# A change to a kernel

A Trainium2 kernel in raw Bass. Each change is traced through the code before it is run; then its result is given, and at the end why.

## The inputs

From the reference program:

~~~python
D_MODEL = 1024
BATCH = 1
SEQ = 256
DEPTH = 2
GRID_W = 64
CTX_LEN = 256
EPS = 1e-6
NEG_INF = -1e30
D_A = 1024
K_A = 3
N_HEADS = 8
N_KV = 2
HEAD_DIM = 128
GROUP = N_HEADS // N_KV
Q_W = N_HEADS * HEAD_DIM
KV_W = N_KV * HEAD_DIM
WINDOW = 128
BLOCK = 128
ROPE_THETA = 10000.0
D_C = 1024
K_C = 4
LRU_BLOCKS = 8
LRU_BS = D_C // LRU_BLOCKS
LRU_C = 8.0
D_D = 1024
K_D = 31
N_BRANCH = 4
D_FF = -(-8 * D_MODEL // (3 * 256)) * 256
SPLIT_SIZES = (D_A, D_A, D_A, Q_W, KV_W, KV_W, D_C, D_C, D_D, D_D, N_BRANCH * D_MODEL)
N_IN = 3 * D_A + Q_W + 2 * KV_W + 2 * D_C + 2 * D_D + N_BRANCH * D_MODEL
kernel_name = 'hybrid_parallel_dit_block'
_drawn_inputs = setup_inputs
def setup_inputs(seed: int = 0) -> dict:
    key = jax.random.key(seed)
    ks = iter(jax.random.split(key, 40))
    f32 = jnp.float32
    def nrm(shape, scale):
        return jax.random.normal(next(ks), shape, f32) * scale
    u = jax.random.uniform(next(ks), (DEPTH, 2, D_C), f32, 0.9, 0.999)
    s = u ** (1.0 / LRU_C)
    lam = jnp.log(s) - jnp.log1p(-s)
    return {
        'x': nrm((BATCH, SEQ, D_MODEL), 1.0),
        'c': nrm((BATCH, D_MODEL), 1.0),
        'ctx': nrm((BATCH, CTX_LEN, D_MODEL), 1.0),
        'c_ctx': nrm((D_MODEL,), 1.0),
        'w_mod': nrm((DEPTH, D_MODEL, 6 * D_MODEL), 0.5 * D_MODEL ** -0.5),
        'b_mod': nrm((DEPTH, 6 * D_MODEL), 0.02),
        'g_mix': 1.0 + nrm((DEPTH, D_MODEL), 0.02),
        'w_in': nrm((DEPTH, D_MODEL, N_IN), D_MODEL ** -0.5),
        'conv_a': nrm((DEPTH, K_A, D_A), K_A ** -0.5),
        'sink': nrm((DEPTH, N_HEADS), 0.5),
        'conv_c': nrm((DEPTH, K_C, D_C), K_C ** -0.5),
        'conv_c_b': nrm((DEPTH, D_C), 0.02),
        'lru_wa': nrm((DEPTH, 2, LRU_BLOCKS, LRU_BS, LRU_BS), LRU_BS ** -0.5),
        'lru_ba': nrm((DEPTH, 2, D_C), 0.02),
        'lru_wx': nrm((DEPTH, 2, LRU_BLOCKS, LRU_BS, LRU_BS), LRU_BS ** -0.5),
        'lru_bx': nrm((DEPTH, 2, D_C), 0.02),
        'lru_lam': lam,
        'conv_d': nrm((DEPTH, K_D, D_D), K_D ** -0.5),
        'conv_d_b': nrm((DEPTH, D_D), 0.02),
        'ln_d_g': 1.0 + nrm((DEPTH, D_D), 0.02),
        'ln_d_b': nrm((DEPTH, D_D), 0.02),
        'w_a_out': nrm((DEPTH, D_A, D_MODEL), D_A ** -0.5),
        'w_b_out': nrm((DEPTH, Q_W, D_MODEL), Q_W ** -0.5),
        'w_c_out': nrm((DEPTH, D_C, D_MODEL), D_C ** -0.5),
        'w_d_out': nrm((DEPTH, D_D, D_MODEL), D_D ** -0.5),
        'w_out': nrm((DEPTH, D_MODEL, D_MODEL), D_MODEL ** -0.5),
        'g_ffn': 1.0 + nrm((DEPTH, D_MODEL), 0.02),
        'w_ffn_in': nrm((DEPTH, D_MODEL, 2 * D_FF), D_MODEL ** -0.5),
        'w_ffn_out': nrm((DEPTH, D_FF, D_MODEL), D_FF ** -0.5),
        'g_final': 1.0 + nrm((D_MODEL,), 0.02),
    }
def setup_inputs(seed=0):
    import zlib
    import numpy as np
    out = dict(_drawn_inputs(seed))
    spreads = {}
    factors = {'g_mix': 3.714,
     'sink': 8.0,
     'lru_ba': 48.656,
     'lru_bx': 37.798,
     'conv_d_b': 38.489,
     'ln_d_g': 64.0,
     'ln_d_b': 64.0,
     'g_ffn': 7.502,
     'g_final': 8.419,
     'conv_c_b': 3.563}
    for name, (base, spread) in spreads.items():
        noise = np.random.default_rng([zlib.crc32(name.encode()), seed]).standard_normal(out[name].shape)
        drawn = base * np.exp(spread * noise) if base else spread * noise
        out[name] = jnp.asarray(drawn.astype(out[name].dtype))
    for name, factor in factors.items():
        out[name] = (out[name] * factor).astype(out[name].dtype)
    return out
~~~

## The kernel

This version passes the check below. Parts that the changes do not touch are left out, as marked.

~~~python
from contextlib import ExitStack
import numpy as np
import concourse.bass as bass
from concourse import mybir
P = 128
F32 = mybir.dt.float32
F32R = mybir.dt.float32r
ALU = mybir.AluOpType
ACT = mybir.ActivationFunctionType
AX = mybir.AxisListType
ds = bass.ds
DEPTH = 2
D = 1024
KC = D // P
NX = 256
NC = 256
NT = NX + NC
HEADS, KVH, HD = 8, 2, 128
# ... lines 19 to 26 left out
SLAB = KC * 2 * P
HALF = SLAB // 2
NMOD = 6 * KC // 2
MOD_FIRST = 2 * KC // 2
MOD_IN = {(0, "d_out"): (2, MOD_FIRST // 2, 2), (0, "w_out"): (2, MOD_FIRST // 2 + 4, 0), (0, "ff_in0"): (2, NMOD // 2, 0),
          (0, "ff_in1"): (1, NMOD // 2 + KC, 0)}
CONV_SHARES = {"c_out": (5, 5, 5, 5, 5, 5, 5, 3), "b_out": (4, 5, 5, 5, 5, 5, 5, 5), "a_cu": (4,) * 8, "a_b": (4, 4, 4, 3)}
CONV_EARLY = sum(CONV_SHARES["c_out"])
# ... lines 35 to 37 left out
    taps.insert(CONV_EARLY, (0, TAPS_D - 1))
    return taps
def conv_taps(stage, n):
    first = 0
    for name, shares in CONV_SHARES.items():
        if name == stage:
            first += sum(shares[:n])
# ... lines 45 to 51 stand in the diff
_cols, _at = {}, 0
for _name, _n in (("b_mod", 48), ("g_mix", 8), ("g_ffn", 8), ("conv_a", 24), ("conv_c", 32), ("conv_c_b", 8),
                  ("ba", 16), ("bx", 16), ("lam", 16), ("conv_d", 248), ("conv_d_b", 8), ("ln_g", 8), ("ln_b", 8),
                  ("g_final", 8), ("sink", 8)):
    _cols[_name] = _at
    _at += _n
NPRM = _at
STAGES = [("c_in", 8), ("kv", 2), ("q", 4), ("d_in", 8), ("c_out", 8), ("b_out", 8), ("a_cu", 8), ("a_b", 4),
          ("a_out", 8), ("d_out", 8), ("w_out", 4)]
# ... lines 61 to 63 left out
def pair_base(layer, stage):
    n = layer * LAYER_SLABS
    for name, k in STAGES:
        if name == stage:
            return n // 2
        n += k
    raise KeyError(stage)
# ... lines 71 to 79 left out
def build(nc, stream, modw, lruw, xT, cT, prm, rope, consts, outT):
    with ExitStack() as ctx:
# ... lines 82 to 85 left out
        X = sb("X", KC * NT)
        HH = sb("HH", KC * NT, F32R)
        HL = sb("HL", KC * NT, F32R)
        ZH = sb("ZH", KC * NT, F32R)
        ZL = sb("ZL", KC * NT, F32R)
        S = sb("S", KC * NT)
        G = sb("G", KC * GW)
        CD = sb("CD", KC * NT)
        PADA = sb("PADA", 2 * GW)
        RAW = sb("RAW", 2 * SLAB)
        WH = sb("WH", 2 * SLAB, F32R)
        WL = sb("WL", 2 * SLAB, F32R)
        TMP = sb("TMP", 7 * NT)
        PRM = sb("PRM", DEPTH * NPRM)
# ... lines 100 to 104 left out
        SILC = sb("SILC", 32 * KC)
# ... lines 106 to 112 left out
        PS = ctx.enter_context(nc.psum_tensor("PS", [P, 8, 512], F32))
        HB = LT[:, 32:64]
        EPSC, EPS4 = EPST[:, 0:1], EPST[:, 1:2]
        IDENT, ONES, ROT = CST[:, 0:P], CST[:, P:2 * P], CST[:, 2 * P:3 * P]
# ... lines 117 to 119 left out
        def tmp(i, a=0, b=NT):
            return TMP[:, i * NT + a:i * NT + b]
        KT = [tmp(0), tmp(1)]
        VT = [[TMP[:, (2 + c // 2) * NT + (c % 2) * 256 + kv * P:(2 + c // 2) * NT + (c % 2) * 256 + kv * P + P]
               for c in range(4)] for kv in range(KVH)]
        PR = [tmp(4), PADA[:, 0:NT]]
        PT = [tmp(5), PADA[:, NT:2 * NT]]
        QS = [[S[:, (2 + s) * NT + q * P:(2 + s) * NT + q * P + P] for q in range(4)] for s in range(2)]
# ... lines 128 to 137 left out
        def row(t, j, w=NT, a=0):
            return t[:, j * NT + a:j * NT + a + w] if isinstance(j, int) else t[:, ds(j * NT + a, w)]
# ... lines 140 to 143 left out
        def bank(b, w=NT, a=0):
            return PS[:, b, a:a + w]
# ... lines 146 to 153 left out
        hi_done = [sem(f"hi_done{s}") for s in range(2)]
        lo_done = [sem(f"lo_done{s}") for s in range(2)]
# ... lines 156 to 230 left out
        L = []
# ... lines 232 to 235 left out
        def all_out(e, l, stage):
            for s in range(2):
                e.wait_ge(slab_out[s], pair_base(l, stage) + 1)
        def read(e, l, stage):
            for s in range(2):
                e.wait_ge(tile_done[s], 2 * pair_base(l, stage))
        def out_of(e, l, stage, n):
            e.wait_ge(slab_out[n % 2], pair_base(l, stage) + n // 2 + 2)
# ... lines 244 to 248 left out
        def _(sp):
            def load(n, s):
                sp.dma_start(RAW[:, s * SLAB:(s + 1) * SLAB], slab_of(stream, n)).then_inc(raw_loaded[s], 16)
            def load_mod(n, s):
                sp.dma_start(CD[:, s * SLAB:(s + 1) * SLAB], slab_of(modw, n)).then_inc(mod_loaded[s], 16)
# ... lines 254 to 256 left out
            for j in range(2):
                part = slice(j * KC // 2 * NT, (j + 1) * KC // 2 * NT)
                sp.dma_start(X[:, part], xT[:, part]).then_inc(x_loaded[j], 16)
# ... lines 260 to 272 left out
            for l in range(DEPTH):
# ... lines 274 to 276 left out
                def loads(first, end, mods=0, use=0):
                    cuts = [pair_base(l, name) - 1 for name in ("d_in", "c_out", "b_out")]
                    edges = [first] + [x for x in cuts if first < x < end] + [end]
                    for lo, hi in zip(edges, edges[1:]):
                        moved = 8 if cuts[0] <= lo < cuts[1] else -8 if cuts[1] <= lo < cuts[2] else 0
                        with sp.Fori(lo, hi) as i:
                            for s in range(2):
                                sp.wait_ge(lo_done[s], 2 * (i + 1))
                                load(2 * i + (2 + s + moved), s)
                                for r in range(mods):
                                    slot = r if mods == 2 else s
                                    u = i + (use - first) if mods == 1 else 2 * i + (use - 2 * first + s)
                                    sp.wait_ge(mod_used[slot], u)
                                    load_mod(2 * u + slot, slot)
                at = pair_base(l, "c_in")
                for name in [k for ll, k in MOD_IN if ll == l]:
                    mods, use, skip = MOD_IN[l, name]
                    end = pair_base(l, name) + dict(STAGES)[name] // 2
                    start = pair_base(l, name) + skip
# ... lines 296 to 299 left out
                    loads(start, end, mods, use)
                    at = end
                loads(at, (l + 1) * LAYER_SLABS // 2 - (l == DEPTH - 1))
            sp.wait_ge(fin_v, 1 + KC)
            sp.dma_start(outT, CD[:, 0:KC * NX]).then_inc(out_stored, 16)
            sp.wait_ge(out_stored, 16)
        @block.gpsimd
        def _(pool):
            def low(m, s, h):
                pool.wait_ge(hi_done[s], 2 * m + (h + 1))
# ... lines 310 to 318 stand in the diff
                    first, halves = pair_base(l, name) + 1, 0 if name == "c_in" else 2 if l == 0 or name in POOL_WHOLE else 1
                    if halves == runs[-1][2]:
                        first = runs.pop()[0]
# ... lines 322 to 337 stand in the diff
                return nc.tensor.matmul(out, lhs, rhs, start=start, stop=stop)
            def begin(m, s, halves=2):
                pe.wait_ge(lo_done[s], 2 * m + halves)
                pe.wait_ge(slab_out[s], m + 1)
            def second_half(m, s):
                pe.wait_ge(lo_done[s], 2 * m + 2)
            def in_order(l, name, first):
                i = [x for x, _ in STAGES].index(name)
                if first:
                    l, name = (l, STAGES[i - 1][0]) if i else (l - 1, STAGES[-1][0])
                return l <= 0 or name in POOL_WHOLE
            def products(s, t, z, w, k, nk=KC):
                zh, zl = z
                out = bank(2 * s + t, w)
                a = s * SLAB + k * 2 * P + t * P
                wh, wl = WH[:, a:a + P], WL[:, a:a + P]
# ... lines 354 to 356 left out
            def slab(m, s, ops, nk=KC, before=None, mods=(), ready=None, order=(0, 1), halves=2):
                begin(m, s, halves)
                if ready is not None:
                    for k in range(nk):
                        pe.wait_ge(ready[0], (k + 1) * ready[1])
                        if k == KC // 2 and halves == 1:
                            second_half(m, s)
                        for t, (z, w) in enumerate(ops):
                            last = products(s, t, z, w, k, nk)
                            if k == nk - 1:
                                last.then_inc(tile_done[s], 1)
# ... lines 368 to 371 left out
                for j, t in enumerate(order):
                    z, w = ops[t]
                    for k in range(nk):
                        if before is not None and z is Z and (t == 0 or ops[0][0] is not Z):
                            before(k)
                        if j == 0 and k == KC // 2 and halves == 1:
                            second_half(m, s)
                        last = products(s, t, z, w, k, nk)
                    last.then_inc(tile_done[s], 1)
                    for slot, u in mods:
                        (mod_products, mod_columns)[j](slot, u)
            def stage(l, name, ops, nk=KC, before=None, pairs=None, ready=None):
                b = pair_base(l, name)
                first, end = pairs or (0, dict(STAGES)[name] // 2)
                mods, use, skip = MOD_IN.get((l, name), (0, 0, 0))
                def pair(i, start):
                    for s in range(2):
# ... lines 389 to 392 left out
                        slab(i + b, s, ops, nk, before if start == 0 else None, slots, ready if start == 0 and s == 0 else None,
                             halves=1 if in_order(l, name, start == 0) else 2)
                if first == 0:
                    pair(0, 0)
                    first = 1
                for lo, hi in [(first, skip), (skip, end)] if skip > first else [(first, end)]:
# ... lines 399 to 401 left out
            def mod_rows_of(slot, w):
                for k in range(KC):
                    g = k % 4
                    last = nc.tensor.matmul(PS[32 * g:32 * g + 32, 5 + slot, 0:2 * P], SILC[:, 32 * k:32 * k + 32],
                                            w[:, k * 2 * P:(k + 1) * 2 * P], start=k < 4, stop=k >= 4,
                                            tile_position=(0, 32 * g))
                last.then_inc(mod_used[slot], 1)
# ... lines 409 to 411 left out
            def mod_columns(slot, u):
                pe.wait_ge(mod_copied[slot], u + 1)
                at = 8 * u + (4 * slot - mod_base[0])
                for t in range(2):
                    last = mm(PS[:, 4, ds(at + 2 * t, 2)] if not isinstance(at, int) else PS[:, 4, at + 2 * t:at + 2 * t + 2],
                              MROW[slot][:, t * P:(t + 1) * P], SEL, True, True)
                last.then_inc(mod_cols, 1)
            H, Z = (HH, HL), (ZH, ZL)
            mod_base = [0]
            pe.wait_ge(par_loaded, 32)
            def square_sums(l, nm, w, tiles_):
                for k in tiles_:
                    pe.wait_ge(L[l][nm + "_a"].sem if l < DEPTH else fin_a, k + 1)
                    last = mm(bank(7, w), ONES, row(S, k, w), k == 0, k == KC - 1)
                return last
            def stage_and_sums(l, name, nk, before, after, nm, w, wo):
                b = pair_base(l, name)
                for n in range(4):
# ... lines 430 to 432 left out
                    slab(i + b, s, [(Z, wo), (Z, wo)], nk, before if n == 0 else None, slots,
                         halves=1 if in_order(l, name, i == 0) else 2)
                pe.wait_ge(L[after][nm + "_s"].sem if after < DEPTH else fin_s, KC - 3)
                mm(bank(7, w), ONES, row(S, 0, w), True, False)
                square_sums(after, nm, w, range(KC - 2, KC)).then_inc(L[after][nm + "_p"].sem if after < DEPTH else fin_p, 1)
            def squares(l, nm, w):
                for k in range(KC):
                    pe.wait_ge(L[l][nm + "_a"].sem, k + 1)
                    last = mm(bank(7, w), ONES, row(S, k, w), k == 0, k == KC - 1)
                last.then_inc(L[l][nm + "_p"].sem, 1)
# ... lines 443 to 454 left out
            for l in range(DEPTH):
# ... lines 456 to 461 left out
                def gates(n):
# ... lines 463 to 465 left out
                    for g in range(4):
                        last = mm(bank(4 + g), CD[:, n * NT + g * P:n * NT + (g + 1) * P], tmp(n % 2), True, True)
                    last.then_inc(a["ci_p"].sem, 1)
# ... lines 469 to 484 left out
                for c in range(NT // P):
                    out = PS[:, 2 + c // 2, (c % 2) * 2 * P:(c % 2 + 1) * 2 * P]
                    for k in range(KC):
# ... lines 488 to 491 left out
                        last = mm(out, HL[:, h0:h0 + P], WH[:, w0:w0 + 2 * P], False, k == KC - 1)
                    if c % 2:
                        last.then_inc(tile_done[1], 1)
# ... lines 495 to 505 left out
                def scores(n, u, kv, s):
                    if u == 0:
                        pe.wait_ge(a["di_qs"].sem, n + 1)
                    if u < 2:
                        last = mm(bank(4 + u), QS[s][u], KT[kv], True, True)
                    else:
                        for q in range(2):
                            last = mm(bank(6, NC, q * NC), QS[s][2 + q],
                                      KT[kv][:, NX:NT], True, True)
                    last.then_inc(a["di_s"].sem, 1)
                def turn(n, u):
                    pe.wait_ge(dv.sem, dv.at(n, f"q{u}"))
                    for q in range(4):
                        last = nc.tensor.transpose(bank(4 + u, P, q * P), PR[u % 2][:, q * P:(q + 1) * P], IDENT)
                    last.then_inc(dp.sem, 1)
                def weigh(n, u, kv):
                    pe.wait_ge(da.sem, da.at(n, f"t{u}"))
                    if u < 2:
                        for q in range(4):
                            last = mm(bank(7, P, u * P), VT[kv][q], PT[u][:, q * P:(q + 1) * P], q == 0, q == 3)
                    else:
                        for q in range(2):
                            for r in range(2):
                                last = mm(bank(7, P, NX + q * P), VT[kv][2 + r],
                                          PT[0][:, (2 * q + r) * P:(2 * q + r + 1) * P], r == 0, r == 1)
                    last.then_inc(dp.sem, 1)
                for n in range(HEADS):
                    kv, s = n // (HEADS // KVH), n % 2
# ... lines 534 to 542 left out
                    for x, steps in parts + [("", 2 * KC)]:
                        for done in range(done, steps):
# ... lines 545 to 547 left out
                            last = products(s, t, H, W, k)
                            if k == KC - 1:
                                last.then_inc(tile_done[s], 1)
# ... lines 551 to 556 left out
                stage(l, "c_out", [(H, W), (Z, W)], before=lambda k: pe.wait_ge(a["ci_l"].sem, k + 1), pairs=(0, 3))
# ... lines 558 to 560 left out
                stage(l, "b_out", [(H, W), (Z, W)], before=lambda k: pe.wait_ge(a["bz_l"].sem, a["bz_l"].at(k, "z")))
# ... lines 562 to 567 left out
                for k in range(KC):
                    last = mm(bank(4, W), ONES, row(CD, k, W), k == 0, k == KC - 1)
                last.then_inc(lp.sem, 1)
                stage(l, "a_out", [(H, W), (Z, W)], pairs=(1, 2))
                pe.wait_ge(la.sem, la.at(0, f"q{KC - 1}"))
                for k in range(KC):
                    last = mm(seqs(bank(5, W), seqs_of(l)), ONES, padded(k, seqs_of(l)), k == 0, k == KC - 1)
                last.then_inc(lp.sem, 1)
# ... lines 576 to 583 left out
                stage_and_sums(l, "w_out", KC, lambda k: pe.wait_ge(a["ws_v"].sem, k + 1), l, "n2", W, W)
# ... lines 585 to 593 left out
        def _(act):
            def fn(out, in_, f, **kw):
                return nc.scalar.activation(out, in_, f, **kw)
            def high(m, s):
                act.wait_ge(raw_loaded[s], 16 * m + 16)
                for h in range(2):
                    x = slice(s * SLAB + h * HALF, s * SLAB + (h + 1) * HALF)
                    fn(WH[:, x], RAW[:, x], ACT.Copy).then_inc(hi_done[s], 1)
# ... lines 602 to 612 left out
            def stage(l, name, body, high_first=True, some=None):
                b, pairs = pair_base(l, name), dict(STAGES)[name] // 2
                last = (l, name) == (DEPTH - 1, STAGES[-1][0])
# ... lines 616 to 629 left out
                lo, hi = some or (0, pairs - last)
                for start, end in [(lo, skip), (skip, hi)] if skip > lo else [(lo, hi)]:
                    with act.Fori(start, end) as i:
                        for s in range(2):
                            one(i, s, start=start)
                if last:
                    for s in range(2):
                        one(pairs - 1, s, more=False)
            def norm_squares(l, nm, w, tiles_):
                for k in tiles_:
                    fn(row(S, k, w) if k else bank(7, w), row(X, k, w), ACT.Square)\
                        .then_inc(L[l][nm + "_a"].sem if l < DEPTH else fin_a, 1)
            def stage_and_squares(l, name, after, nm, w):
                b, end = pair_base(l, name), (l, name) == (DEPTH - 1, STAGES[-1][0])
                mods, use, skip = MOD_IN.get((l, name), (0, 0, 0))
                table(ACT.Sqrt)
                for n in range(4):
# ... lines 647 to 649 left out
                    if n < (2 if end else 3):
                        tiles(i + b, s)
                        high(i + b + 1, s)
                    first = L[l][residual_of(name) + "_v"]
                    act.wait_ge(first.sem, first.at(n, "x0"))
# ... lines 655 to 657 left out
            def norm_root(l, nm, c_all):
                na, np_ = L[l][nm + "_a"].sem, L[l][nm + "_p"].sem
                act.wait_ge(np_, 1)
                fn(tmp(0, 0, c_all * NX), bank(7, c_all * NX), ACT.Sqrt, scale=1.0 / D, bias=EPSC).then_inc(na, 1)
            def norm_high(l, nm, shift, c_all):
                na, nv = L[l][nm + "_a"].sem, L[l][nm + "_v"].sem
# ... lines 664 to 670 stand in the diff
                    act.wait_ge(L[l - 1]["lam_v"].sem, len(L[l - 1]["lam_v"].names))
                ls = L[l]["lam_a"].sem
                fn(LT[:, 0:16], par(l, "lam", 0, 16), ACT.Abs).then_inc(ls, 1)
                act.wait_ge(ls, 1)
                fn(LT[:, 16:32], LT[:, 0:16], ACT.Exp, scale=-1.0).then_inc(ls, 1)
            act.wait_ge(in_loaded, 16)
            fn(SG[:, :], CIN[:, :], ACT.Sigmoid).then_inc(sigmoid_c, 1)
            for k in range(KC):
                act.wait_ge(x_loaded[k // (KC // 2)], 16)
                fn(row(S, k), row(X, k), ACT.Square).then_inc(L[0]["n1_a"].sem, 1)
# ... lines 681 to 689 left out
            for l in range(DEPTH):
# ... lines 691 to 693 left out
                if l > 0:
                    norm_root(l, "n1", 2)
                    high(pair_base(l, "c_in"), 1)
# ... lines 697 to 701 left out
                b = pair_base(l, "c_in")
# ... lines 703 to 791 left out
                def stage_q(n, s):
                    fn(row(S, 2 + s, W), row(CD, n, W), ACT.Copy).then_inc(a["di_qs"].sem, 1)
                def d_in(n, s, m, more=True):
# ... lines 795 to 852 left out
                def a_cu(n, s, m):
# ... lines 854 to 857 left out
                    if l:
                        fn(row(S, n, W, NX), bank(6 + s, W), ACT.Copy).then_inc(sa.sem, 1)
                stage(l, "a_cu", a_cu)
                def a_b(n, s, m):
# ... lines 862 to 886 left out
                for s in range(2):
# ... lines 888 to 890 left out
                    if s:
                        act.wait_ge(tile_done[s], 2 * b + 1)
                        for k in range(KC - 1):
                            out_of(act, l, "d_out", k)
                            fn(row(ZH, k, W), row(S, k, W), ACT.Copy).then_inc(a["ws_a"].sem, 1)
# ... lines 896 to 903 left out
                fn(row(ZH, KC - 1, W), row(S, KC - 1, W), ACT.Copy).then_inc(a["ws_a"].sem, 1)
# ... lines 905 to 925 left out
        def _(dve):
            V = nc.vector
            def tt(out, x, y, op):
                return V.tensor_tensor(out, x, y, op)
            def stt(out, x, sc, y, op0, op1):
                return V.scalar_tensor_tensor(out, x, sc, y, op0, op1)
            def ts(out, x, s1, s2, op0, op1=None):
                return V.tensor_scalar(out, x, s1, s2, op0, op1) if op1 is not None else V.tensor_scalar(out, x, s1, None, op0)
            MUL, ADD, SUB, MAX = ALU.mult, ALU.add, ALU.subtract, ALU.max
            def stage(l, name, body, some=None):
                b, pairs = pair_base(l, name), dict(STAGES)[name] // 2
                last = (l, name) == (DEPTH - 1, STAGES[-1][0])
# ... lines 938 to 948 left out
            def low(m, s):
                dve.wait_ge(hi_done[s], 2 * m + 2)
                x = slice(s * SLAB + HALF, (s + 1) * SLAB)
                tt(WL[:, x], RAW[:, x], WH[:, x].bitcast(F32), SUB).then_inc(lo_done[s], 1)
            def z_low(n, w, src):
                return tt(row(ZL, n, w), src, row(ZH, n, w).bitcast(F32), SUB)
            def decay_rates(l):
# ... lines 956 to 961 left out
                V.reciprocal(z, k0).then_inc(lv.sem, 1)
                dve.wait_ge(lv.sem, lv.at(0, "inv"))
                tt(z, z, y, MUL).then_inc(lv.sem, 1)
                dve.wait_ge(lv.sem, lv.at(0, "z"))
                tt(z2, z, z, MUL).then_inc(lv.sem, 1)
                dve.wait_ge(lv.sem, lv.at(0, "z2"))
                ts(k0, z2, 1.0 / 15, None, MUL).then_inc(lv.sem, 1)
                for j in range(6, 0, -1):
                    dve.wait_ge(lv.sem, lv.at(0, f"p{j}"))
                    stt(k0, k0, 1.0 / (2 * j + 1), z2, ADD, MUL).then_inc(lv.sem, 1)
                dve.wait_ge(lv.sem, lv.at(0, "p0"))
                stt(k0, k0, 1.0, z, ADD, MUL).then_inc(lv.sem, 1)
                dve.wait_ge(lv.sem, lv.at(0, "log"))
                stt(k0, k0, 2.0, pos, MUL, ADD).then_inc(lv.sem, 1)
# ... lines 976 to 980 left out
            V.memset(EPSC, EPS).then_inc(eps_set, 1)
            V.memset(EPS4, 4 * EPS).then_inc(eps_set, 1)
            V.memset(SILC[:, :], 0.0).then_inc(eps_set, 1)
            dve.wait_ge(eps_set, 3)
            dve.wait_ge(sigmoid_c, 1)
            tt(SILC[:, :].rearrange("p (k c) -> p k c", c=32)[:, :, 0:2], CIN[:, :].rearrange("p (k c) -> p k c", c=2),
               SG[:, :].rearrange("p (k c) -> p k c", c=2), MUL).then_inc(silu_c, 1)
            dve.wait_ge(par_loaded, 32)
            for l in range(DEPTH):
# ... lines 990 to 995 left out
                def modulation(lo, hi, cols, names, which, g, off):
                    dve.wait_ge(mod_cols, cols)
                    for c in range(2):
                        tt(MOD[:, c * 48 + lo:c * 48 + hi], PS[:, 4, 0:96].rearrange("p (n c) -> p c n", c=2)[:, c, lo:hi],
                           par(l, "b_mod", lo, hi - lo), ADD).then_inc(mv.sem, 1)
                    dve.wait_ge(mv.sem, mv.at(0, names[0]))
                    for c in range(2 if names[1] else 0):
                        stt(AMP[:, (2 * which + c) * KC:(2 * which + c + 1) * KC],
                            MOD[:, c * 48 + off:c * 48 + off + KC], 1.0, par(l, g, 0, KC), ADD, MUL).then_inc(mv.sem, 1)
                    if names[1]:
                        dve.wait_ge(mv.sem, mv.at(0, names[1]))
                ts(BD2[:, :], par(l, "conv_d_b", 0, KC), 2.0, None, MUL).then_inc(mv.sem, 1)
# ... lines 1008 to 1014 stand in the diff
                        dve.wait_ge(x_loaded[s], 16)
                    inverse_root("n1", 2)
                    for s in range(2):
                        dve.wait_ge(mod_used[s], 2)
                    rows = G[:, :].rearrange("p (k n) -> p k n", n=GW)
                    V.memset(rows[:, :, 0:PAD], 0.0).then_inc(slab_out[0], 1)
                    V.memset(rows[:, :, PAD + NX:PAD + NX + 2 * PAD], 0.0)
                    V.memset(rows[:, :, GW - PAD:GW], 0.0).then_inc(slab_out[1], 1)
                modulation(0, 16, MOD_FIRST if l == 0 else (l + 1) * NMOD, ("m1", "a1"), 0, "g_mix", 8)
                if l > 0:
                    modulation(16, 32, (l + 1) * NMOD, ("m3", None), 1, "g_ffn", 32)
                    modulation(32, 48, (l + 1) * NMOD, ("m5", "a3"), 1, "g_ffn", 32)
                def norm(nm, which, shift, c_all):
# ... lines 1028 to 1040 stand in the diff
                    for k in range(KC):
                        if k + 1 < KC:
                            scaled(k + 1)
# ... lines 1044 to 1057 stand in the diff
                        src, w = src_at(k - taps // 2), par(l, name, n + 8 * k)
                        if k == 0 and first_bias is not None:
                            ins = ts(o, src, w, first_bias, MUL, ADD)
                        elif k == 0:
                            ins = ts(o, src, w, None, MUL)
                        else:
                            ins = stt(o, src, w, o, MUL, ADD)
# ... lines 1065 to 1068 left out
                def lows(n):
                    s, m = n % 2, b + n // 2
                    for h in range(2):
                        dve.wait_ge(hi_done[s], 2 * m + (h + 1))
                        x = slice(s * SLAB + h * HALF, s * SLAB + (h + 1) * HALF)
                        tt(WL[:, x], RAW[:, x], WH[:, x].bitcast(F32), SUB).then_inc(lo_done[s], 1)
                def front(n):
# ... lines 1076 to 1087 left out
                    stt(padded(n, C), seqs(tmp(4, 0, W), C), 1.0 / GELU_A, seqs(bank(2 * s + 1, W), C), ADD, MUL).then_inc(fv.sem, 1)
                def gelu(n):
                    s = n % 2
                    dve.wait_ge(fa.sem, fa.at(n, "th"))
                    stt(padded(n, C), seqs(tmp(4, 0, W), C), 1.0, seqs(bank(2 * s + 1, W), C), ADD, MUL).then_inc(slab_out[s], 1)
                def weights(n):
                    for d in range(2):
                        dve.wait_ge(aa.sem, aa.at(n, f"i{d}"))
                        u, i = tmp(n % 2), lru(n, 2 * d + 1)
                        stt(seqs(i, 2), seqs(i, 2), 1.0, seqs(u, 2) if d else ctx_first(u), ADD, MUL).then_inc(av.sem, 1)
                def rests(n):
                    for d in range(2):
                        dve.wait_ge(aa.sem, aa.at(n, f"e{d}"))
                        stt(lru(n, 2 * d), lru(n, 2 * d), 1.0, lru(n, 4 + d), ADD, MUL).then_inc(av.sem, 1)
                def scans(n):
                    for d in range(2):
                        dve.wait_ge(a["ci_s"].sem, a["ci_s"].at(n, f"s{d}"))
                        tt(lru(n, 2 * d + 1), lru(n, 2 * d + 1), lru(n, 2 * d), MUL).then_inc(ar.sem, 1)
                    for d in range(2):
# ... lines 1107 to 1110 left out
                        V.tensor_tensor_scan(h, c, x, 0.0, MUL, ADD).then_inc(ar.sem, 1)
                def outputs(n):
                    dve.wait_ge(ar.sem, ar.at(n, "h1"))
                    tt(seqs(lru(n, 0, W), C), ctx_first(lru(n, 4))[:, 0:C], seqs(lru(n, 5, W), C), ADD).then_inc(ar.sem, 1)
                    dve.wait_ge(ar.sem, ar.at(n, "rec"))
                    dve.wait_ge(slab_out[n % 2], b + n // 2 + 2)
                    stt(seqs(lru(n, 5, W), C), seqs(lru(n, 0, W), C), 0.25, padded(n, C), MUL, MUL).then_inc(ar.sem, 1)
# ... lines 1118 to 1142 left out
                def gated(which, first=False, at=0):
                    def body(n, s, m):
                        sa = a[which + "_a"]
                        dve.wait_ge(sa.sem, sa.at(n, "sg"))
                        if first:
                            tt(row(S, n, W), tmp(at + s, 0, W), bank(2 * s + 1, W), MUL).then_inc(slab_out[s], 1)
                        else:
                            sv = a[which + "_v"]
                            dve.wait_ge(slab_out[1 - s], m + (1 + s))
                            tt(bank(7, W), tmp(s, 0, W), bank(2 * s + 1, W), MUL).then_inc(sv.sem, 1)
                            dve.wait_ge(sv.sem, sv.at(n, "t"))
                            tt(row(S, n, W), row(S, n, W), bank(7, W), ADD).then_inc(slab_out[s], 1)
                    return body
                def rotated(sa, sv, sp_, n, s, out):
                    for t in range(2):
                        dve.wait_ge(sa.sem, sa.at(n, f"x{t}" if "x0" in sa.names else f"c{t}"))
                        tt(out(t), bank(2 * s + t, NX), COS, MUL).then_inc(*((slab_out[s], 1) if t else (sv.sem, 1)))
                    turned(sv, sp_, n, s, out)
                def turned(sv, sp_, n, s, out):
                    for t in range(2):
                        dve.wait_ge(sp_.sem, sp_.at(n, f"r{t}"))
                        tt(bank(4 + 2 * s + t, NX), bank(4 + 2 * s + t, NX), SIN, MUL).then_inc(sv.sem, 1)
                        dve.wait_ge(sv.sem, sv.at(n, f"b{t}"))
                        tt(out(t), out(t), bank(4 + 2 * s + t, NX), ADD).then_inc(sv.sem, 1)
                b = pair_base(l, "kv")
                kv = a["kv_v"]
                dve.wait_ge(rope_loaded, 16)
                for t in range(2):
# ... lines 1171 to 1174 left out
                    tt(KT[t][:, 0:NX], KR[t][:, 0:NX], COS, MUL).then_inc(kv.sem, 1)
# ... lines 1176 to 1179 left out
                V.tensor_copy(tmp(3), bank(3)).then_inc(slab_out[1], 1)
# ... lines 1181 to 1185 left out
                def d_in_slab(n, s, m):
# ... lines 1187 to 1218 left out
                    stt(padded(n, C), padded(n, C), 1.0, seqs(bank(2 * s, W), C), ADD, MUL).then_inc(slab_out[s], 1)
# ... lines 1220 to 1242 left out
                    conv_d(conv_taps("c_out", n))
# ... lines 1244 to 1252 left out
                for n in range(KC):
                    s, m, taps = n % 2, b + n // 2, conv_taps("b_out", n)
# ... lines 1255 to 1260 left out
                    tt(part, tmp(s, 0, W), bank(2 * s + 1, W), MUL).then_inc(slab_out[s], 1)
                    conv_d(taps[-1:])
                    dve.wait_ge(slab_out[s], m + 2)
                    tt(row(S, n, W), row(S, n, W), part, ADD).then_inc(a["bo_v"].sem, 1)
                V.memset(PADA[:, :], 0.0).then_inc(a["pad_v"].sem, 1)
                dve.wait_ge(a["pad_v"].sem, 1)
                b = pair_base(l, "a_cu")
                for n in range(KC):
# ... lines 1269 to 1277 left out
                    for k in range(TAPS_A):
# ... lines 1279 to 1281 left out
                        (stt(o, src, w, o, MUL, ADD) if k else ts(o, src, w, None, MUL)).then_inc(sv.sem, 1)
# ... lines 1283 to 1288 left out
                for n in range(KC // 2):
# ... lines 1290 to 1293 left out
                    if l:
                        dve.wait_ge(a["ac_a"].sem, a["ac_a"].at(2 * n + 1, "zs"))
                        for t in range(2):
                            tt(bank(6 + t, W), bank(2 * s + t, W), row(S, 2 * n + t, W, NX), MUL).then_inc(sv.sem, 1)
                    else:
# ... lines 1299 to 1301 left out
                        for t in range(2):
                            dve.wait_ge(sv.sem, sv.at(n, f"e{t}"))
                            tt(tmp(2 * s + t, 0, W), bank(2 * s + t, W), tmp(2 * s + t, 0, W), MUL).then_inc(sv.sem, 1)
# ... lines 1305 to 1314 left out
                for k in range(KC):
                    tt(row(CD, k, W), row(CD, k, W), bank(4, W), SUB).then_inc(lv.sem, 1)
                stage(l, "a_out", gated("ao"), some=(1, 2))
                dve.wait_ge(la.sem, la.at(0, "rms"))
                V.reciprocal(bank(4, W), tmp(5, 0, W)).then_inc(lv.sem, 1)
                dve.wait_ge(lv.sem, lv.at(0, "rstd"))
                def ln_gate(k):
                    dve.wait_ge(la.sem, la.at(0, f"g{k}"))
                    stt(row(CD, k, W), row(CD, k, W), par(l, "ln_b", k), bank(5 + k % 2, W), ADD, MUL)\
                        .then_inc(lv.sem, 1)
                for k in range(KC):
                    stt(row(CD, k, W), row(CD, k, W), par(l, "ln_g", k), bank(4, W), MUL, MUL).then_inc(lv.sem, 1)
# ... lines 1327 to 1329 left out
                stage(l, "a_out", gated("ao"), some=(2, 4))
# ... lines 1331 to 1334 left out
                b = pair_base(l, "d_out") + 3
                for s in range(2):
                    if s:
                        for k in range(KC - 1):
                            dve.wait_ge(a["ws_a"].sem, k + 1)
                            z_low(k, W, row(S, k, W)).then_inc(a["ws_v"].sem, 1)
                    dve.wait_ge(tile_done[s], 2 * b + 2)
                    gated("do")(6 + s, s, b)
                    if l == DEPTH - 1 and s == 0:
                        low(b + 1, s)
# ... lines 1345 to 1347 left out
                z_low(KC - 1, W, row(S, KC - 1, W)).then_inc(a["ws_v"].sem, 1)
                if l == DEPTH - 1:
                    low(b + 1, 1)
                def residual(n, s, gt, t):
                    ins = []
                    for c in range(C):
                        x = row(X, 2 * n + t, NX, c * NX)
                        g = MOD[:, ds(2 * n + (t + gt + 48 * c), 1)] if not isinstance(n, int) else \
                            MOD[:, 2 * n + t + gt + 48 * c:2 * n + t + gt + 48 * c + 1]
                        ins.append(stt(x, bank(2 * s + t, NX, c * NX), g, x, MUL, ADD))
# ... lines 1358 to 1361 left out
                def added_and_summed(name, gt, after, nm):
                    b, last = pair_base(l, name), (l, name) == (DEPTH - 1, STAGES[-1][0])
                    half = a[residual_of(name) + "_v"].sem
                    sq, part = (L[after][nm + "_a"].sem, L[after][nm + "_s"].sem) if after < DEPTH else (fin_a, fin_s)
                    for n in range(KC // 2):
                        s, m = n % 2, b + n // 2
                        for k in range(max(1, 2 * n - 2), 2 * n):
                            dve.wait_ge(sq, k + 1)
                            if k > 1:
                                dve.wait_ge(part, k - 1)
                            tt(row(S, 0, W) if k == KC - 3 else bank(7, W), bank(7, W), row(S, k, W), ADD).then_inc(part, 1)
                        dve.wait_ge(tile_done[s], 2 * m + 1)
# ... lines 1374 to 1387 stand in the diff
                        dve.wait_ge(fa.sem, fa.at(n, "sg"))
                        tt(tmp(2 + s, 0, W), tmp(s, 0, W), bank(2 * s, W), MUL).then_inc(fv.sem, 1)
                        dve.wait_ge(fv.sem, fv.at(n, "p"))
                        dve.wait_ge(slab_out[1 - s], m + (1 + s))
                        tt(bank(7, W), tmp(2 + s, 0, W), bank(2 * s + 1, W), MUL).then_inc(fv.sem, 1)
                        dve.wait_ge(fa.sem, fa.at(n, "zh"))
                        z_low(n, W, bank(7, W)).then_inc(slab_out[s], 1)
                    stage(l, f"ff_in{f}", ff_in)
                    all_out(dve, l, f"ff_out{f}")
                    if f == len(FF_PARTS) - 1 and l + 1 < DEPTH:
# ... lines 1398 to 1402 left out
                    if (l, f) != (DEPTH - 1, len(FF_PARTS) - 1):
                        all_out(dve, l, f"ff_in{f + 1}") if f + 1 < len(FF_PARTS) else all_out(dve, l + 1, "c_in")
            dve.wait_ge(fin_a, KC + 1)
            V.reciprocal(tmp(1, 0, NX), tmp(0, 0, NX)).then_inc(fin_v, 1)
            dve.wait_ge(fin_v, 1)
            for k in range(KC):
                stt(CD[:, k * NX:(k + 1) * NX], row(X, k, NX), par(0, "g_final", k), tmp(1, 0, NX), MUL, MUL)\
                    .then_inc(fin_v, 1)
def slab_tiles(w, c0, c1=None, r0=0):
# ... lines 1412 to 1416 left out
    return out.reshape(P, SLAB)
def layer_stream(w_in, w_a, w_b, w_c, w_d, w_out, w_fi, w_fo):
    at = dict(zip(("a_b", "a_c", "a_u", "q", "k", "v", "r_g", "r_u", "d_v", "d_g", "gl"),
# ... lines 1420 to 1424 left out
    def branch(w, n):
        for j in range(KC):
            c = at["gl"] + n * D + j * P
            g, y = (slab_tiles(x, a, a).reshape(P, KC, 2, P)[:, :, 0] for x, a in ((w_in, c), (w, j * P)))
            s.append(np.stack([g, y], axis=2).reshape(P, SLAB))
# ... lines 1430 to 1437 left out
    s.extend(slab_tiles(w_in, at["a_b"] + 2 * j * P) for j in range(KC // 2))
    branch(w_a, 0)
    branch(w_d, 3)
    s.extend(slab_tiles(w_out, 2 * j * P) for j in range(KC // 2))
    first = 0
    for n in FF_PARTS:
        s.extend(slab_tiles(w_fi, (first + j) * P, ff + (first + j) * P) for j in range(n))
        s.extend(slab_tiles(w_fo[first * P:(first + n) * P], 2 * j * P) for j in range(KC // 2))
        first += n
# ... lines 1447 to 1498 left out
~~~

## The check

Each version is built for the chip and then run in the instruction-level simulator with its race detector on. The run must end, and the outputs must be finite and agree with the reference within bounds. A version can fail by a data race, a semaphore race, a deadlock, NaN or inf, wrong values, a read of memory that it has not written, or a refusal by the build. The simulator fills memory that was never written with NaN and refuses most reads of bytes that still belong to an earlier tile.

## Change 1, to the kernel above

~~~diff
--- before.py
+++ after.py
@@ -45,7 +45,7 @@
             return conv_order()[first:first + shares[n]]
         first += sum(shares)
     raise KeyError(stage)
-POOL_WHOLE = ("c_in", "kv", "q", "d_in", "c_out", "b_out", "a_cu", "a_b", "a_out")
+POOL_WHOLE = ("c_in", "kv", "q", "d_in", "c_out", "b_out", "a_cu", "a_b", "a_out", "w_out")
 GELU_C = 0.7978845608028654
 GELU_A = 0.044715
 NEG = -1e30
@@ -310,9 +310,9 @@
                 a, b = s * SLAB + h * HALF, s * SLAB + (h + 1) * HALF
                 nc.gpsimd.tensor_tensor(WL[:, a:b], RAW[:, a:b], WH[:, a:b].bitcast(F32), ALU.subtract)\
                     .then_inc(lo_done[s], 1)
-            for h in range(2):
-                low(0, 0, h)
-            after_norm = [pair_base(1, "c_in")] + [pair_base(l, "ff_in0") for l in range(DEPTH)]
+            for s in range(2):
+                for h in range(2):
+                    low(0, s, h)
             runs = [(0, 1, 0)]
             for l in range(DEPTH):
                 for name, n in STAGES:
@@ -322,16 +322,10 @@
                     runs.append((first, pair_base(l, name) + 1 + n // 2, halves))
             runs[-1] = (runs[-1][0], DEPTH * LAYER_SLABS // 2, runs[-1][2])
             for first, end, halves in [r for r in runs if r[2]]:
-                cuts = sorted({first, end} | {x for m in after_norm for x in (m, m + 1) if first < x < end})
-                for lo, hi in zip(cuts, cuts[1:]):
-                    if lo in after_norm:
+                with pool.Fori(first, end) as m:
+                    for s in range(2):
                         for h in range(halves):
-                            low(lo, 0, h)
-                    else:
-                        with pool.Fori(lo, hi) as m:
-                            for s in range(2):
-                                for h in range(halves):
-                                    low(m, s, h)
+                            low(m, s, h)
         @block.tensor
         def _(pe):
             def mm(out, lhs, rhs, start, stop):
@@ -664,7 +658,7 @@
                 for k in range(KC):
                     for c in range(c_all):
                         act.wait_ge(nv, 1 + k * c_all + c + 1)
-                        fn(row(HH, k, NX, c * NX), row(S, k, NX, c * NX), ACT.Identity,
+                        fn(row(HH, k, NX, c * NX), bank(2 + k % 2, NX, c * NX), ACT.Identity,
                            bias=MOD[:, c * 48 + shift + k:c * 48 + shift + k + 1]).then_inc(na, 1)
             def decay(l):
                 if l > 0:
@@ -1008,7 +1002,7 @@
                 def inverse_root(nm, c_all):
                     na, nv = a[nm + "_a"].sem, a[nm + "_v"].sem
                     dve.wait_ge(na, KC + 1)
-                    V.reciprocal(tmp(1, 0, c_all * NX), tmp(0, 0, c_all * NX)).then_inc(nv, 1)
+                    V.reciprocal(bank(7, c_all * NX), tmp(0, 0, c_all * NX)).then_inc(nv, 1)
                     dve.wait_ge(nv, 1)
                 if l == 0:
                     for s in range(2):
@@ -1028,13 +1022,15 @@
                     na, nv, nh = a[nm + "_a"].sem, a[nm + "_v"].sem, a[nm + "_h"].sem
                     def scaled(k):
                         for c in range(c_all):
-                            stt(row(S, k, NX, c * NX), row(X, k, NX, c * NX),
+                            if k > 1:
+                                dve.wait_ge(nh, (k - 2) * c_all + c + 1)
+                            stt(bank(2 + k % 2, NX, c * NX), row(X, k, NX, c * NX),
                                 AMP[:, (2 * which + c) * KC + k:(2 * which + c) * KC + k + 1],
-                                tmp(1, c * NX, (c + 1) * NX), MUL, MUL).then_inc(nv, 1)
+                                bank(7, NX, c * NX), MUL, MUL).then_inc(nv, 1)
                     def lows(k):
                         for c in range(c_all):
                             dve.wait_ge(na, KC + 1 + k * c_all + c + 1)
-                            stt(row(HL, k, NX, c * NX), row(S, k, NX, c * NX),
+                            stt(row(HL, k, NX, c * NX), bank(2 + k % 2, NX, c * NX),
                                 MOD[:, c * 48 + shift + k:c * 48 + shift + k + 1],
                                 row(HH, k, NX, c * NX).bitcast(F32), ADD, SUB).then_inc(nh, 1)
                     scaled(0)
@@ -1044,14 +1040,7 @@
                         lows(k)
                 if l > 0:
                     inverse_root("n1", 2)
-                def second_lows(name):
-                    m = pair_base(l, name)
-                    for h in range(2):
-                        dve.wait_ge(hi_done[1], 2 * m + (h + 1))
-                        x = slice(SLAB + h * HALF, SLAB + (h + 1) * HALF)
-                        tt(WL[:, x], RAW[:, x], WH[:, x].bitcast(F32), SUB).then_inc(lo_done[1], 1)
                 norm("n1", 0, 0, 2)
-                second_lows("c_in")
                 def conv(out, src_at, n, c, name, taps, step, first_bias=None, some=None):
                     o = seqs(out, c)
                     for k in some or range(taps):
@@ -1374,14 +1363,13 @@
                         residual(n, s, gt, 0)[-1].then_inc(half, 1)
                         dve.wait_ge(tile_done[s], 2 * m + 2)
                         residual(n, s, gt, 1)[-1].then_inc(slab_out[s], 1)
-                        if l == DEPTH - 1 and n < (2 if last else 3):
+                        if l == DEPTH - 1 and name not in POOL_WHOLE and n < (2 if last else 3):
                             low(m + 1, s)
                 added_and_summed("w_out", 16, l, "n2")
                 if l == 0:
                     modulation(32, 48, NMOD, ("m5", "a3"), 1, "g_ffn", 32)
                 inverse_root("n2", C)
                 norm("n2", 1, 24, C)
-                second_lows("ff_in0")
                 for f in range(len(FF_PARTS)):
                     fa, fv = a[f"fi{f}_a"], a[f"fi{f}_v"]
                     def ff_in(n, s, m):
~~~

### Trace

1. Hunks in order.
 - `POOL_WHOLE` gains `"w_out"`: feeds `halves`, `in_order` and a new DVE guard.
 - Pool start: `low(0, s, h)` for both slots; `after_norm` goes.
 - Pool runs: one plain `Fori` over both slots; touches WL, RAW, WH, `hi_done`, `lo_done`.
 - ACT `norm_high`: input moves from `row(S, k, ...)` to `bank(2 + k % 2, NX, c * NX)`.
 - `inverse_root`: the reciprocal goes to bank 7 instead of `tmp(1)`.
 - `norm`: `scaled` writes banks 2 and 3 with an `nh` wait for k > 1; `lows` reads those banks.
 - `second_lows` and its two calls go.
 - `added_and_summed`: DVE `low(m + 1, s)` is skipped for names in `POOL_WHOLE`.

2. Who makes each low half for w_out in layer 1? The stage has 4 slabs, two pairs, base b. The Pool run entry is first = b+1, end = b+1+2, so pairs b+1 and b+2, where b+2 is ff_in0's first pair. `halves` is now 2, so the Pool makes all four halves of each pair. DVE formerly made half 1 through `low(m + 1, s)` for n = 0, 1, 2 (pair b+1 slots 0 and 1, pair b+2 slot 0) and `second_lows("ff_in0")` for pair b+2 slot 1. Both are removed. Each slot still gets exactly 2 increments of `lo_done` per pair. Pair b itself belongs to d_out's run: the Pool makes half 0 and DVE's `low(b + 1, s)` makes half 1, unchanged. The counts agree.

3. Pair 0 and layer 1's c_in pair. For layer 0, `low(0, 1, h)` on the Pool replaces `second_lows("c_in")`: `hi_done[1]` of 1 and 2, `lo_done[1]` up to 2. The c_in entry has `halves` 0, merges with `(0, 1, 0)` into (0, 5, 0) and is skipped; pairs 1 to 4 stay with DVE's `lows(n)`. Layer 0's last run ends at pair_base(1, "c_in") + 1, so that pair gets both slots on the Pool. Nothing is made twice.

4. Can the Pool now stall? It takes slot 0 then slot 1 of each pair and waits only `hi_done`. ACT's `high` waits `raw_loaded`; slot 1 after a norm is issued after `norm_root`, as `high(pair_base(l, "c_in"), 1)` shows for l > 0. That chain needs PE sums and DVE residuals of finished pairs, never a later Pool product. No cycle appears in the printed lines; ACT's call sites for ff_in0 and for pair 0 are left out.

5. PE half-slab starts. `in_order(1, "ff_in0", True)` looks at w_out, so it is now true: `begin` waits `lo_done` 2m+1, then `second_half` waits 2m+2 before k = 4. The Pool issues h = 0 then h = 1 with counted completions, and each Q7 core runs its share of one before the next, so 2m+1 means half 0. For w_out's first pair the previous stage is d_out, outside `POOL_WHOLE`, so it waits for both. This closes.

6. Operand legality. `scaled` reads X (SBUF) and bank 7 (PSUM) with a pointer scalar from AMP: one tensor from PSUM. `lows` reads a bank and HH: one tensor. The reciprocal writes fp32 to PSUM. ACT reads PSUM fp32. All four are legal for their engines.

7. Bank 7. ACT's Sqrt reads it, and its increment makes `na` KC+1; `inverse_root` waits for that and then overwrites bank 7. `nv` reaches 1 before `scaled` reads. PE next writes bank 7 in `gates`, which needs `tmp(n % 2)` from DVE convolutions issued after the norm. In ff_in DVE itself writes it. No overlap is visible.

8. Can PE write banks 2 and 3 during the norm? `products` uses `bank(2 * s + t)`, so slot 1 writes them. The first slab is slot 0, banks 0 and 1, and its `ready` loop waits `(k + 1) * ready[1]`, through k = 7, assuming `ready` carries `nh`; the caller is left out. All lows are then finished, and each of them waited for its ACT copy. The earlier residual reads of these banks were DVE's own.

9. `nh` waits. Sequence: scaled(0), scaled(1), lows(0), scaled(2), lows(1), and so on to scaled(7), lows(6), lows(7). With c_all = 2, scaled(2) waits `nh` 1 and 2; lows(0) gives 2. scaled(7) waits 11 and 12; lows(5) gives 12. No deadlock, and no value is overwritten before its lows: ACT's copy of that row is covered by the `na` wait in lows.

10. Order inside one bank between ACT and DVE, c_all = 2, k = 0. DVE issues the stt for c = 0 into bank 2 columns 0 to 255, `.then_inc(nv, 1)`, so `nv` = 2. ACT waits `nv` at 1 + 0 + 0 + 1 = 2 and starts Identity on bank 2 columns 0 to 255. DVE's next instruction is the stt for c = 1, into bank 2 columns 256 to 511, and `if k > 1` gives it no wait at all. Does anything hold it behind ACT's read? It waits neither `na` nor anything else from ACT. The DVE write and the ACT read share a bank and all quadrants and are unordered.

11. Is that harmless because the columns differ? The Trainium skill's PSUM page says no: two engines on one bank and quadrant at once raise PSUM_COLLISION even at disjoint columns, and it tells authors to guard by bank, not address. Both operations cover 256 columns on 128 partitions and are released by the same completion, so they overlap in practice.

12. A middle trip, k = 4: scaled(4) waits `nh` 5 then 6, both met by lows(2), which precedes it. ACT(4, 0) is released by `nv` = 10 while DVE writes (4, 1) in bank 2. The last trip, k = 7, does the same in bank 3. The lows add more: lows(0, c = 0) waits only `na` KC+2 and reads bank 2 while ACT may be on (0, 1) in bank 2; the page counts reads against reads too. Before the change these accesses were in S, where banks do not matter.

13. With C = 1, which the c loops allow for layer 1's n2, one instruction fills a row's bank and the next row uses the other, so the hazard is absent there. It is present in layer 0's n1, called as `norm("n1", 0, 0, 2)`, the first norm that runs. The existing `rotated` waits for ACT's `x{t}` before reading the same bank in DVE, consistent with ordering by bank.

14. Weighing: the Pool handover, counts, operand rules and byte-level ordering all hold. The one fault is the unordered sharing of banks 2 and 3 by DVE and ACT, first met in layer 0's n1 by DVE's c = 1 write and ACT's c = 0 read. No byte is both written and read in disorder, so a detector judging bytes alone would pass it. The forecast is a PSUM bank conflict.

Verdict before the run: it fails with a data race (chance of passing: 35 in 100).

### Result

The version failed with a data race.

~~~text
PsumBankConflict: PSUM bank conflict (core 0): Activation READ(PS) and the earlier DVE WRITE(PS) both use PSUM bank 2, partitions 0-31, and nothing orders them: the earlier instruction is DVE instruction #33 and engine Activation is only synchronized with DVE instructions through #32.
Prior Instruction I-13605 : DVE TensorScalarPtr out=[dt.float32@PS_set+1280:[[4096, 128], [1, 256]]] in=[dt.float32@X_set+256:[[4096, 128], [1, 256]], dt.float32@AMP_set+8:[[32, 128], [1, 1]], dt.float32@PS_set+3840:[[4096, 128], [1, 256]]] op0=AluOpType.mult reverse0=False op1=AluOpType.mult reverse1=False apply_transpose=False is_tensor_scalar_addr=False is_scalar_tensor_tensor=True is_tensor_tensor_scan=False negate_second_output=False  update:S[n1_v_0]++1
Current Instruction I-10787 : ACT Activation wait:S[n1_v_0]>=2 out=[dt.float32r@HH_set:[[4096, 128], [1, 256]]] in=[dt.float32@PS_set+1024:[[4096, 128], [1, 256]], dt.float32@MOD_set:[[96, 128], [1, 1]], 1, 0] func=ActivationFunctionType.Identity  update:S[n1_a_0]++1
~~~

## Trying a fix

Steps 10 and 12 found this: S[n1_v_0]>=2 releases ACT I-10787 after DVE #32, while DVE #33 writes PS+1280 in bank 2. A repair can order whole rows in both directions, ACT behind both writes and `lows` behind both ACT reads.

~~~diff
--- before.py
+++ after.py
@@ -658,5 +658,5 @@
                 for k in range(KC):
                     for c in range(c_all):
-                        act.wait_ge(nv, 1 + k * c_all + c + 1)
+                        act.wait_ge(nv, 1 + (k + 1) * c_all)
                         fn(row(HH, k, NX, c * NX), bank(2 + k % 2, NX, c * NX), ACT.Identity,
                            bias=MOD[:, c * 48 + shift + k:c * 48 + shift + k + 1]).then_inc(na, 1)
@@ -1030,5 +1030,5 @@
                     def lows(k):
                         for c in range(c_all):
-                            dve.wait_ge(na, KC + 1 + k * c_all + c + 1)
+                            dve.wait_ge(na, KC + 1 + (k + 1) * c_all)
                             stt(row(HL, k, NX, c * NX), bank(2 + k % 2, NX, c * NX),
                                 MOD[:, c * 48 + shift + k:c * 48 + shift + k + 1],
~~~

ACT now reads a row's bank only after both DVE writes, and `lows` reads it only after both ACT reads; `scaled(k + 2)` follows those lows in DVE order. `scaled(0)` brings `nv` to 3 before `lows(0)` waits, so no cycle forms, and with `c_all` 1 the counts are unchanged. The remaining risk is an unordered use of bank 2, 3 or 7 in a left-out line, or a fault in the Pool handover that the first one hid. Chance of passing: 85 in 100.

The patched version passed the check.

The run confirms that row-wide waits order banks 2 and 3 in both directions and that the Pool handover passes; the patched version was not run on a chip. The patch cures the fault and keeps the move into PSUM. With `c_all` 2 it gives up ACT's read of c = 0 beside DVE's c = 1 write, and the c = 0 lows beside ACT's c = 1 read. Neither hunk was tested alone.

## Why change 1 failed

The deciding rule, in the Trainium skill's PSUM page, is that ordering between two engines goes by bank and quadrant, not by column. Before the change the values lay in `row(S, ...)`, in SBUF, which has no such banks, so a wait per column part was enough.

A chip would be harmed whenever the two overlap: the page measures ScalarE reads against VectorE writes on disjoint columns as a collision; the colliding reads mostly return wrong data, while a write that collides only with a read landed intact.

The trace in hindsight. The forecast was right. Step 10 decided it, and step 11 supplied the bank rule.

Step 12 holds too: 1 + 4 * 2 + 0 + 1 = 10 is right, and the wait for `nh` 6 before the c = 1 write of scaled(4) is met by lows(2), so it does not hold that write behind ACT(4, 0). Its point about `lows` mattered to the repair, which needed a second hunk for that direction.

Step 2 is inexact in one place: `second_lows("ff_in0")` made both halves of pair b+2 slot 1, not only half 1, as its `for h in range(2)` shows. The counts after the change are as step 2 gives them.

Step 11 goes too far in its last sentence. Only ACT's read waits for the completion of the c = 0 write; DVE's c = 1 write waits for no semaphore, as step 10 says. The message shows that the two are unordered, not that they overlap in time.

Step 8 rested on the left-out caller of `ready`, and step 4 on left-out ACT call sites. The patched version passes with the Pool handover intact, which settles those doubts for the simulator only.

To carry over. When a scratch row moves from SBUF into PSUM and is filled in column parts by one engine while another reads each finished part, check ordering per bank and quadrant: the next part's write needs another bank or other quadrants, or the accesses of the two engines to the shared bank and quadrants need waits in both directions.
